# A change to a kernel

A Trainium2 kernel in Tile. Each change is traced through the code before it is run; then its result is given, and at the end why.

## The inputs

From the reference program:

~~~python
D_MODEL = 1024
BATCH = 1
SEQ = 1024
DEPTH = 1
DEC_BATCH = 1
DEC_SEQ = 1024
PAST_LEN = 128
HEAD_DIM = 64
N_HEADS = 8
N_KV = 2
GROUP = N_HEADS // N_KV
ATT_WIDTH = N_HEADS * HEAD_DIM
KV_WIDTH = N_KV * HEAD_DIM
GM_HEADS = 8
GM_HD = 64
GM_WIDTH = GM_HEADS * GM_HD
MIX_WIDTH = ATT_WIDTH + GM_WIDTH
IN_WIDTH = ATT_WIDTH + 2 * KV_WIDTH + 2 * GM_WIDTH
BLK = 128
WINDOW = 128
CHUNK = 128
N_BUCKETS = 32
MAX_DIST = 128
D_FF = int(math.ceil(8 * D_MODEL / 3 / 256) * 256)
EPS = 1e-6
NEG = -1e30
kernel_name = "hymba_style_window_gqa_gmlp_encoder"
_drawn_inputs = setup_inputs
def setup_inputs(seed: int = 0) -> dict:
    key = jax.random.key(seed)
    ks = jax.random.split(key, 20)
    f = jnp.float32
    nrm = lambda k, shape, s: jax.random.normal(k, shape, f) * s
    L = DEPTH
    return {
        "x_prompt": nrm(ks[0], (BATCH, SEQ, D_MODEL), 1.0),
        "x_sample": nrm(ks[1], (DEC_BATCH, DEC_SEQ, D_MODEL), 1.0),
        "rel_bias_table": nrm(ks[2], (N_BUCKETS, N_HEADS), 0.5),
        "norm1": 1.0 + nrm(ks[3], (L, D_MODEL), 0.05),
        "w_in": nrm(ks[4], (L, D_MODEL, IN_WIDTH), D_MODEL ** -0.5),
        "q_gain": 1.0 + nrm(ks[5], (L, HEAD_DIM), 0.05),
        "k_gain": 1.0 + nrm(ks[6], (L, HEAD_DIM), 0.05),
        "sink": nrm(ks[7], (L, N_HEADS), 0.5),
        "v_gain": 1.0 + nrm(ks[8], (L, GM_WIDTH), 0.05),
        "w_s": nrm(ks[9], (L, GM_HEADS, CHUNK, CHUNK), CHUNK ** -0.5),
        "b_s": 1.0 + nrm(ks[10], (L, GM_HEADS, CHUNK), 0.1),
        "attn_out_gain": 1.0 + nrm(ks[11], (L, ATT_WIDTH), 0.05),
        "gmlp_out_gain": 1.0 + nrm(ks[12], (L, GM_WIDTH), 0.05),
        "w_o": nrm(ks[13], (L, MIX_WIDTH, D_MODEL), MIX_WIDTH ** -0.5),
        "norm2": 1.0 + nrm(ks[14], (L, D_MODEL), 0.05),
        "w_gate": nrm(ks[15], (L, D_MODEL, D_FF), D_MODEL ** -0.5),
        "w_up": nrm(ks[16], (L, D_MODEL, D_FF), D_MODEL ** -0.5),
        "w_down": nrm(ks[17], (L, D_FF, D_MODEL), D_FF ** -0.5),
    }
def setup_inputs(seed=0):
    import zlib
    import numpy as np
    out = dict(_drawn_inputs(seed))
    spreads = {}
    factors = {'sink': 64.0, 'v_gain': 3.129, 'b_s': 3.565}
    for name, (base, spread) in spreads.items():
        noise = np.random.default_rng([zlib.crc32(name.encode()), seed]).standard_normal(out[name].shape)
        drawn = base * np.exp(spread * noise) if base else spread * noise
        out[name] = __import__('jax').numpy.asarray(drawn.astype(out[name].dtype))
    for name, factor in factors.items():
        out[name] = (out[name] * factor).astype(out[name].dtype)
    return out
~~~

## The kernel

This version passes the check below.

~~~python
import math
from contextlib import ExitStack
import concourse.bass as bass
import concourse.tile as tile
from concourse import mybir
from concourse.masks import make_identity
from concourse._compat import with_exitstack
F32 = mybir.dt.float32
F32R = mybir.dt.float32r
F16 = mybir.dt.float16
AF = mybir.ActivationFunctionType
ALU = mybir.AluOpType
AX = mybir.AxisListType
P = 128
D = 1024
KD = D // P
NT = 16
TS = 8
NH = 8
NKV = 2
HD = 64
AW = 512
GW = 512
NF = 22
EPS = 1e-6
NEG = -1e30
SQRT_2_PI = math.sqrt(2.0 / math.pi)
GROUP = 4
FG = 2
@with_exitstack
def kernel_body(
    ctx: ExitStack,
    tc: tile.TileContext,
    xn: bass.AP,
    xT: bass.AP,
    w_in: bass.AP,
    w_o: bass.AP,
    wg: bass.AP,
    wu: bass.AP,
    wd: bass.AP,
    wsT: bass.AP,
    bsT: bass.AP,
    g1: bass.AP,
    go: bass.AP,
    n2: bass.AP,
    qg2: bass.AP,
    kg2: bass.AP,
    sink: bass.AP,
    vg: bass.AP,
    tab: bass.AP,
    onehot: bass.AP,
    out: bass.AP,
):
    nc = tc.nc
    cp = ctx.enter_context(tc.tile_pool(name="cp", bufs=1))
    sm = ctx.enter_context(tc.tile_pool(name="sm", bufs=4))
    big = ctx.enter_context(tc.tile_pool(name="big", bufs=4))
    k4p = ctx.enter_context(tc.tile_pool(name="k4p", bufs=1))
    psm = ctx.enter_context(tc.tile_pool(name="psm", bufs=4, space=bass.MemoryType.PSUM))
    psx = ctx.enter_context(tc.tile_pool(name="psx", bufs=4, space=bass.MemoryType.PSUM))
    dr = ctx.enter_context(tc.tile_pool(name="dr", bufs=1, space=bass.MemoryType.DRAM))
    slots = {"L": 10, "M": 8, "XL": 3, "XN": 3, "S": 11}
    def k4(tag, name, shape=(P, D), dt=F32):
        return k4p.tile(list(shape), dt, tag=tag, name=name, bufs=slots[tag])
    def h16(name, shape=(P, KD, 512), dt=F32R):
        return big.tile(list(shape), dt, tag="h16", name=name)
    def small(name, w, bufs=2, dt=F32):
        return sm.tile([P, w], dt, tag=f"s_{name}", name=name, bufs=bufs)
    def mm(name, shape):
        return psm.tile(list(shape), F32, tag="mm", name=name)
    def xx(name, shape):
        return psx.tile(list(shape), F32, tag="xx", name=name)
    def split(hi, lo, src):
        nc.scalar.copy(hi, src)
        nc.vector.tensor_sub(lo, src, hi.bitcast(F32))
    def split_gain(hi, lo, src, gain):
        nc.scalar.mul(hi, src, gain)
        nc.vector.scalar_tensor_tensor(lo, src, gain, hi.bitcast(F32), ALU.mult, ALU.subtract)
    load = nc.sync.dma_start
    store = nc.sync.dma_start
    ident = cp.tile([P, P], F32, name="ident")
    make_identity(nc, ident)
    nhalf = cp.tile([P, 16], F32, name="nhalf")
    nc.gpsimd.memset(nhalf, -0.5)
    phalf = cp.tile([P, 2], F32, name="phalf")
    nc.gpsimd.memset(phalf, 0.5)
    ones = k4("S", "ones", (P, P))
    nc.gpsimd.memset(ones, 1.0)
    def const(name, shape, src):
        t = cp.tile(list(shape), F32, name=name)
        nc.scalar.dma_start(t, src)
        return t
    g1s = const("g1s", [P, KD], g1)
    qgs = const("qgs", [P, 1], qg2)
    kgs = const("kgs", [P, 1], kg2)
    sks = const("sks", [P, NH], sink.to_broadcast([P, NH]))
    gos = const("gos", [P, KD], go)
    bss = const("bss", [P, NH], bsT)
    qg8 = cp.tile([P, 1], F32, name="qg8")
    nc.vector.tensor_scalar_mul(qg8, qgs, 1.0 / math.sqrt(HD))
    def rsqrt_mean(name, ms, w, eps):
        t = small(name + "_e", w)
        nc.vector.tensor_scalar_add(t, ms, eps)
        r = small(name + "_r", w)
        nc.gpsimd.tensor_tensor(r, t, nhalf[:, :w], ALU.pow)
        return r
    mix_a = [dr.tile([P, AW], F32, name=f"mix_a{t}") for t in range(NT)]
    mix_g = [dr.tile([P, GW], F32, name=f"mix_g{t}") for t in range(NT)]
    x1_d = [dr.tile([P, D], F32, name=f"x1_d{t}") for t in range(NT)]
    t_d = [[dr.tile([P, 4, 512], F32, name=f"t_d{s}_{i}") for i in range(7)] for s in range(2)]
    act_d = [dr.tile([P, NF // 2, 2, 512], F32, name=f"act_d{i}") for i in range(7)]
    wt_d = [dr.tile([P, NF // 2, 512], F32, name=f"wt_d{i}") for i in range(2)]
    SKEW = 640
    row_d = dr.tile([NH, P * SKEW + P], F32, name="row_d")
    rstd1 = [cp.tile([P, 1], F32, name=f"rstd1_{t}") for t in range(NT)]
    w_in_v = w_in.rearrange("(k p) c -> p k c", p=P)
    wq_hi = h16("wq_hi")
    wq_lo = h16("wq_lo")
    wkv = h16("wkv", (P, 2, KD, 256))
    hT = {}
    def split_x(t):
        st = k4("XL", f"xs{t}", (P, KD, P))
        load(st, xT[t])
        hi = k4("S", f"xh{t}", (P, KD, P), F32R)
        lo = k4("S", f"xl{t}", (P, KD, P), F32R)
        split(hi, lo, st)
        hT[t] = lambda k, hi=hi, lo=lo: (hi[:, k, :], lo[:, k, :])
    def calc_rstd1(t):
        xt = k4("XN", f"xn{t}")
        load(xt, xn[t])
        ms = small("x_ms", 1)
        nc.scalar.activation(xt, xt, AF.Square, scale=1.0 / 32.0, accum_out=ms)
        e = small("x_e", 1)
        nc.vector.tensor_scalar_add(e, ms, EPS)
        nc.gpsimd.tensor_tensor(rstd1[t], e, nhalf[:, :1], ALU.pow)
    def mm3(ps, x, w_hi, w_lo, first, last):
        xh, xl = x
        nc.tensor.matmul(ps, xh, w_hi, start=first, stop=False)
        nc.tensor.matmul(ps, xh, w_lo, start=False, stop=False)
        nc.tensor.matmul(ps, xl, w_hi, start=False, stop=last)
    def load_wq(k):
        st = k4("XN", f"wq{k}", (P, AW))
        load(st, w_in_v[:, k, 0:AW])
        split_gain(wq_hi[:, k, :], wq_lo[:, k, :], st, g1s[:, k : k + 1])
    def load_wkv(k0):
        st = k4("XN", f"wkv{k0}", (P, 4, 256))
        load(st, w_in_v[:, k0 : k0 + 4, AW : AW + 256])
        for j in range(4):
            k = k0 + j
            split_gain(wkv[:, 0, k, :], wkv[:, 1, k, :], st[:, j, :], g1s[:, k : k + 1])
    pq0 = [mm(f"pq{t}", [P, AW]) for t in range(GROUP)]
    his, los = [], []
    for k in range(KD):
        load_wq(k)
        if k % 2 == 0:
            st = k4("XL", f"xs_s{k}", (P, 2, GROUP, P))
            lo = k4("L", f"xl_s{k}", (P, 2, GROUP, P), F32R)
            hi = k4("M", f"xh_s{k}", (P, 2, GROUP, P), F32R)
            his.append(hi)
            los.append(lo)
        j = k % 2
        load(st[:, j], xT[0:GROUP, :, k, :].rearrange("t p j -> p t j"))
        split(hi[:, j], lo[:, j], st[:, j])
        for t in range(GROUP):
            mm3(pq0[t], (hi[:, j, t, :], lo[:, j, t, :]), wq_hi[:, k, :], wq_lo[:, k, :], k == 0, k == KD - 1)
    for t in range(GROUP):
        hT[t] = lambda k, t=t: (his[k // 2][:, k % 2, t, :], los[k // 2][:, k % 2, t, :])
    for k0 in (0, 4):
        load_wkv(k0)
    tabs = cp.tile([NKV * 16 + 1, NH], F32, name="tabs")
    nc.gpsimd.memset(tabs, NEG)
    nc.scalar.dma_start(tabs[0:32, :], tab)
    oh = k4("S", "oh", (33, 512))
    nc.scalar.dma_start(oh, onehot)
    ps_row = xx("ps_row", [NH, 512])
    nc.tensor.matmul(ps_row, tabs, oh, start=True, stop=True)
    rows = k4("S", "rows", (NH, 512))
    nc.vector.tensor_copy(rows, ps_row)
    store(
        bass.AP(
            tensor=row_d.tensor,
            offset=row_d.offset,
            ap=[[P * SKEW + P, NH], [SKEW + 1, P], [1, 512]],
        ),
        rows[:, None, :].to_broadcast([NH, P, 512]),
    )
    bias = h16("bias", (P, NH, 384), F32)
    load(
        bias,
        bass.AP(
            tensor=row_d.tensor,
            offset=row_d.offset + 127,
            ap=[[SKEW, P], [P * SKEW + P, NH], [1, 384]],
        ),
    )
    junk = k4("S", "junk", (P, KD, P))
    vss = cp.tile([P, 2], F32, name="vss")
    nc.gpsimd.memset(vss, 0.0)
    nc.scalar.activation(junk, wkv[:, 0, :, P:256].bitcast(F32), AF.Square, accum_out=vss[:, 0:1])
    ps_v = xx("ps_v", [P, 2])
    nc.tensor.matmul(ps_v, ones, vss, start=True, stop=True)
    vtot = cp.tile([P, 1], F32, name="vtot")
    nc.vector.tensor_scalar_add(vtot, ps_v[:, 0:1], 1e-37)
    sv = cp.tile([P, 1], F32, name="sv")
    isv = cp.tile([P, 1], F32, name="isv")
    nc.gpsimd.tensor_tensor(sv, vtot, nhalf[:, :1], ALU.pow)
    nc.gpsimd.tensor_tensor(isv, vtot, phalf[:, :1], ALU.pow)
    nc.vector.tensor_scalar_mul(sv, sv, 512.0)
    nc.vector.tensor_scalar_mul(isv, isv, 1.0 / 512.0)
    kT = {}
    vS = {}
    def seq_tiles(s):
        kT[s] = [[k4("L", f"k{c}{s}_{v}", (P, TS * P), F32R) for v in range(NKV)] for c in "hl"]
        vS[s] = k4("L", f"v{s}", (P, TS, 2, P), F16)
    qT = {}
    live = {}
    def proj_pieces(t):
        s, i = divmod(t, TS)
        if t < GROUP:
            pq = pq0[t]
        else:
            pq = mm(f"pq{t}", [P, AW])
            for k in range(KD):
                mm3(pq, hT[t](k), wq_hi[:, k, :], wq_lo[:, k, :], k == 0, k == KD - 1)
                yield
        r1 = rstd1[t]
        qk = k4("S", f"qk{t}")
        live[t] = qk
        nc.scalar.mul(qk[:, 0:AW], pq, r1)
        pkv = mm(f"pkv{t}", [P, 256])
        for k in range(KD):
            mm3(pkv, hT[t](k), wkv[:, 0, k, :], wkv[:, 1, k, :], k == 0, k == KD - 1)
            if k % 2:
                yield
        nc.scalar.mul(qk[:, AW : AW + P], pkv[:, 0:P], r1)
        rs = small("rs", 1)
        nc.vector.tensor_mul(rs, r1, sv)
        nc.scalar.mul(vS[s][:, i, 0, :], pkv[:, P:256], rs)
        nc.vector.scalar_tensor_tensor(
            vS[s][:, i, 1, :], pkv[:, P:256], rs, vS[s][:, i, 0, :], ALU.mult, ALU.subtract
        )
        yield
    def qk_norm(t):
        qk = live[t]
        sq = k4("XN", f"sq{t}")
        nc.scalar.activation(sq[:, 0:640], qk[:, 0:640], AF.Square, scale=0.125)
        ss = small("qk_ss", 10)
        nc.vector.tensor_reduce(ss, sq[:, 0:640].rearrange("p (h d) -> p h d", d=HD), AX.X, ALU.add)
        live[t] = (qk, rsqrt_mean("qk", ss, 10, EPS))
    def qk_scale(t):
        qk, rqk = live[t]
        kd = qk[:, 640:896].rearrange("p (v c d) -> p v c d", v=NKV, c=2)
        nc.vector.tensor_tensor(
            kd,
            qk[:, AW : AW + P].rearrange("p (v d) -> p v d", v=NKV)[:, :, None, :].to_broadcast([P, NKV, 2, HD]),
            rqk[:, 8:10][:, :, None, None].to_broadcast([P, NKV, 2, HD]),
            ALU.mult,
        )
        qd = qk[:, 0:AW].rearrange("p (h d) -> p h d", h=NH)
        nc.vector.tensor_tensor(qd, qd, rqk[:, 0:8][:, :, None].to_broadcast([P, NH, HD]), ALU.mult)
    def qk_transpose(t):
        s, i = divmod(t, TS)
        qk = live.pop(t)[0]
        pk = mm(f"pk{t}", [P, NKV, P])
        for v in range(NKV):
            nc.tensor.transpose(pk[:, v, :], qk[:, 640 + v * P : 640 + (v + 1) * P], ident)
        for v in range(NKV):
            split_gain(
                kT[s][0][v][:, i * P : (i + 1) * P],
                kT[s][1][v][:, i * P : (i + 1) * P],
                pk[:, v, :],
                kgs,
            )
        qt = k4("S", f"qt{t}", (P, NH, P), F32R)
        pt = mm(f"pt{t}", [P, NH // 2, P])
        for j in range(NH // 2):
            nc.tensor.transpose(pt[:, j, :], qk[:, j * P : (j + 1) * P], ident)
        pairs = qt.rearrange("p (a b) t -> p a b t", b=2)
        for b in range(2):
            rows, other = slice(b * HD, b * HD + HD), slice((1 - b) * HD, (2 - b) * HD)
            nc.scalar.mul(pairs[rows, :, b, :], pt[rows], qg8[rows])
            nc.vector.scalar_tensor_tensor(
                pairs[other, :, b, :], pt[rows], qg8[rows], pairs[rows, :, b, :].bitcast(F32), ALU.mult, ALU.subtract
            )
        qT[t] = qt
    class Attn:
        def __init__(self, t):
            self.t = t
            self.s, self.i = divmod(t, TS)
            self.lo_b, hi_b = max(self.i - 1, 0), min(self.i + 1, TS - 1)
            self.nb = hi_b - self.lo_b + 1
            self.W = self.nb * P
            self.off = (self.lo_b - self.i + 1) * P
            self.mx = small("mx", NH)
            self.sums = small("sums", NH)
            self.prs = {}
            self.pTs = {}
        def scores(self, h):
            t, W = self.t, self.W
            hp, j = divmod(h, 2)
            if j == 0:
                self.prs[hp] = k4("M", f"sc{t}_{hp}", (P, 2, 384))
            sc = self.prs[hp]
            v = h // 4
            ps = xx(f"ps{t}_{h}", [P, 384])
            keys = slice(self.lo_b * P, self.lo_b * P + W)
            nc.tensor.matmul(ps[:, :W], qT[t][:, h, :], kT[self.s][0][v][:, keys], start=True, stop=False)
            nc.tensor.matmul(ps[:, :W], qT[t][:, h, :], kT[self.s][1][v][:, keys], start=False, stop=True)
            nc.vector.tensor_tensor_reduce(
                out=sc[:, j, :W],
                in0=ps[:, :W],
                in1=bias[:, h, self.off : self.off + W],
                scale=1.0,
                scalar=NEG,
                op0=ALU.add,
                op1=ALU.max,
                accum_out=self.mx[:, h : h + 1],
            )
            if j == 1:
                nm = small("nm", 2)
                nc.vector.tensor_scalar_mul(nm, self.mx[:, h - 1 : h + 1], -1.0)
                for j in range(2):
                    nc.scalar.activation(
                        sc[:, j, :W],
                        sc[:, j, :W],
                        AF.Exp,
                        bias=nm[:, j : j + 1],
                        accum_out=self.sums[:, h - 1 + j : h + j],
                    )
        def norm(self):
            ab = small("ab", 16)
            m = small("m", NH)
            nc.vector.tensor_max(m, self.mx, sks)
            nc.vector.tensor_sub(ab[:, 0:8], self.mx, m)
            nc.vector.tensor_sub(ab[:, 8:16], sks, m)
            nc.scalar.activation(ab, ab, AF.Exp)
            self.ab = ab
        def norm2(self):
            ab = self.ab
            den = small("den", NH)
            nc.vector.tensor_mul(den, self.sums, ab[:, 0:8])
            nc.vector.tensor_add(den, den, ab[:, 8:16])
            nc.vector.reciprocal(den, den)
            self.f = small("f", NH)
            nc.vector.scalar_tensor_tensor(self.f, ab[:, 0:8], isv, den, ALU.mult, ALU.mult)
        def turn(self, h):
            t, W = self.t, self.W
            if h % 2 == 0:
                self.pT = k4("M", f"pT{t}_{h}", (P, 2, 2, 384), F16)
            sc = self.prs[h // 2]
            pt = xx(f"ptr{t}_{h}", [P, 384])
            for b in range(self.nb):
                nc.tensor.transpose(pt[:, b * P : (b + 1) * P], sc[:, h % 2, b * P : (b + 1) * P], ident)
            pT = self.pT[:, h % 2]
            nc.scalar.copy(pT[:, 0, :W], pt[:, :W])
            nc.vector.tensor_sub(pT[:, 1, :W], pt[:, :W], pT[:, 0, :W])
            self.pTs[h] = pT
        def pv(self, h):
            if h == 0:
                self.po = mm(f"po{self.t}", [P, NH, HD])
            pT = self.pTs.pop(h)
            v = h // 4
            for b in range(self.nb):
                vh = vS[self.s][:, self.lo_b + b, 0, v * HD : (v + 1) * HD]
                vl = vS[self.s][:, self.lo_b + b, 1, v * HD : (v + 1) * HD]
                bs = slice(b * P, (b + 1) * P)
                nc.tensor.matmul(self.po[:, h, :], pT[:, 0, bs], vh, start=b == 0, stop=False)
                nc.tensor.matmul(self.po[:, h, :], pT[:, 0, bs], vl, start=False, stop=False)
                nc.tensor.matmul(self.po[:, h, :], pT[:, 1, bs], vh, start=False, stop=b == self.nb - 1)
        def finish(self):
            t = self.t
            o = k4("S", f"o{t}", (P, 2, AW))
            nc.vector.tensor_tensor(
                o[:, 0].rearrange("p (h d) -> p h d", h=NH),
                self.po,
                self.f[:, :, None].to_broadcast([P, NH, HD]),
                ALU.mult,
            )
            ms = small("a_ms", 1)
            nc.scalar.activation(o[:, 1], o[:, 0], AF.Square, scale=1.0 / math.sqrt(AW), accum_out=ms)
            self.o, self.ra = o, rsqrt_mean("a", ms, 1, EPS)
        def finish2(self):
            o = self.o
            nc.vector.tensor_scalar_mul(o[:, 0], o[:, 0], self.ra)
            store(mix_a[self.t], o[:, 0])
    wgl = {}
    def load_gw(nm_, c0):
        hi = h16(f"w{nm_}_hi")
        lo = h16(f"w{nm_}_lo")
        wgl[nm_] = (hi, lo)
        for k0 in range(0, KD, 2):
            st = k4("XL", f"st{nm_}{k0}", (P, 2, 512))
            load(st, w_in_v[:, k0 : k0 + 2, c0 : c0 + 512])
            for j in range(2):
                k = k0 + j
                split_gain(hi[:, k, :], lo[:, k, :], st[:, j, :], g1s[:, k : k + 1])
    pxg = {}
    def gm_pieces(t, z):
        nm_ = ("gv", "gu")[z]
        if z == 0:
            pxg[t] = k4("S", f"xg{t}", (P, 2, GW))
        ps = mm(f"p{nm_}{t}", [P, GW])
        for k in range(KD):
            mm3(ps, hT[t](k), wgl[nm_][0][:, k, :], wgl[nm_][1][:, k, :], k == 0, k == KD - 1)
            yield
        nc.scalar.mul(pxg[t][:, z], ps, rstd1[t])
        yield
    def run(it, n=None):
        while n is None or n > 0:
            if next(it, "end") == "end":
                return False
            if n is not None:
                n -= 1
        return True
    seq_tiles(0)
    for t in range(GROUP):
        calc_rstd1(t)
    for t in range(GROUP):
        run(proj_pieces(t))
        qk_norm(t)
        if t >= 1:
            qk_scale(t - 1)
            qk_transpose(t - 1)
    split_x(GROUP)
    calc_rstd1(GROUP)
    prev = done = None
    for n in range(NT + 1):
        if n + 4 == TS:
            seq_tiles(1)
        nxt = n + 3
        filler = iter(())
        if n == NT - 3:
            load_gw("gv", 1280)
        if GROUP <= nxt < NT:
            filler = proj_pieces(nxt)
        elif n in (NT - 2, NT - 1):
            filler = gm_pieces(n - (NT - 2), 0)
        cur = Attn(n) if n < NT else None
        for h in range(NH):
            if prev is not None:
                prev.turn(h)
            if cur is not None:
                cur.scores(h)
            run(filler, 2)
            if prev is not None and h > 0:
                prev.pv(h - 1)
            if h == 1:
                if prev is not None:
                    prev.norm2()
                if GROUP - 1 <= nxt - 1 < NT:
                    qk_scale(nxt - 1)
            if h == 2 and done is not None:
                done.finish2()
            if h == 3 and GROUP - 1 <= nxt - 1 < NT:
                qk_transpose(nxt - 1)
            if h == 4 and n >= 1:
                if nxt + 1 < NT:
                    split_x(nxt + 1)
                    calc_rstd1(nxt + 1)
                elif nxt + 1 < NT + 2:
                    split_x(nxt + 1 - NT)
        run(filler)
        if GROUP <= nxt < NT:
            qk_norm(nxt)
        if cur is not None:
            cur.norm()
        if prev is not None:
            prev.pv(NH - 1)
            prev.finish()
        if cur is not None:
            qT.pop(n - 1, None)
        prev, done = cur, prev
    done.finish2()
    load_gw("gu", 768)
    ws_hi = k4("L", "ws_hi", (P, NH, P), F32R)
    ws_lo = k4("L", "ws_lo", (P, NH, P), F32R)
    st = k4("XL", "ws_st", (P, NH, P))
    load(st, wsT)
    split(ws_hi, ws_lo, st)
    vgs = k4("XN", "vgs", (P, GW))
    nc.scalar.dma_start(vgs, vg.to_broadcast([P, GW]))
    grp = {}
    def gm_chain(t):
        gi, c = divmod(t, GROUP)
        if c == 0:
            grp[gi] = (
                [k4("L", f"u{gi}_{c}", (P, 2, GW)) for c in range(2)],
                [k4("L", f"vh{gi}_{c}", (P, 4, GROUP, HD), F32R) for c in range(2)],
                [k4("L", f"vl{gi}_{c}", (P, 4, GROUP, HD), F32R) for c in range(2)],
            )
        us, vh, vl = grp[gi]
        xg = pxg.pop(t)
        tt = k4("S", f"tt{t}", (P, 2, GW))
        nc.scalar.activation(tt, xg, AF.Square)
        nc.vector.tensor_scalar(tt, tt, 0.044715 * SQRT_2_PI, SQRT_2_PI, ALU.mult, ALU.add)
        nc.vector.tensor_mul(tt, tt, xg)
        nc.scalar.activation(tt, tt, AF.Tanh)
        u2 = us[c // 2][:, c % 2, :]
        nc.vector.scalar_tensor_tensor(xg[:, 0], tt[:, 0], 1.0, xg[:, 0], ALU.add, ALU.mult)
        nc.vector.scalar_tensor_tensor(u2, tt[:, 1], 1.0, xg[:, 1], ALU.add, ALU.mult)
        ms = small("v_ms", 1)
        nc.scalar.activation(tt[:, 0], xg[:, 0], AF.Square, scale=1.0 / math.sqrt(GW), accum_out=ms)
        rv = rsqrt_mean("v", ms, 1, 4.0 * EPS)
        nc.vector.scalar_tensor_tensor(xg[:, 0], xg[:, 0], rv, vgs, ALU.mult, ALU.mult)
        for z in range(2):
            src = xg[:, 0, z * 256 : (z + 1) * 256].rearrange("p (h d) -> p h d", h=4)
            split(vh[z][:, :, c, :], vl[z][:, :, c, :], src)
    def gm_group(gi):
        us, vh, vl = grp[gi]
        for h in range(NH):
            ps = xx(f"sg{gi}_{h}", [P, GROUP, HD])
            z, j = divmod(h, 4)
            vhh, vll = vh[z][:, j], vl[z][:, j]
            nc.tensor.matmul(ps, ws_hi[:, h, :], vhh, start=True, stop=False)
            nc.tensor.matmul(ps, ws_hi[:, h, :], vll, start=False, stop=False)
            nc.tensor.matmul(ps, ws_lo[:, h, :], vhh, start=False, stop=True)
            for c2 in range(2):
                u2 = us[c2][:, :, h * HD : (h + 1) * HD]
                nc.vector.scalar_tensor_tensor(
                    u2, ps[:, c2 * 2 : c2 * 2 + 2, :], bss[:, h : h + 1], u2, ALU.add, ALU.mult
                )
        for c in range(GROUP):
            t = gi * GROUP + c
            g = us[c // 2][:, c % 2, :]
            jk = k4("S", f"gj{t}", (P, GW))
            ms = small("g_ms", 1)
            nc.scalar.activation(jk, g, AF.Square, scale=1.0 / math.sqrt(GW), accum_out=ms)
            rg = rsqrt_mean("g", ms, 1, 4.0 * EPS)
            nc.vector.tensor_scalar_mul(jk, g, rg)
            store(mix_g[t], jk)
    wo_hi, wo_lo = [], []
    def load_wo(k):
        tag = "M" if k < 4 else "L"
        lo = k4(tag, f"wol{k}", (P, D), F32R)
        st = k4("XN", f"wos{k}")
        load(st, w_o[k * P : (k + 1) * P, :])
        hi = k4(tag, f"woh{k}", (P, D), F32R)
        split_gain(hi, lo, st, gos[:, k : k + 1])
        wo_hi.append(hi)
        wo_lo.append(lo)
    for t in range(NT):
        if t + 1 < NT and t >= 1:
            split_x(t + 1)
        if t >= 2:
            run(gm_pieces(t, 0))
        if t >= 4 and t % GROUP == 0:
            gm_group(t // GROUP - 1)
        run(gm_pieces(t, 1))
        if 8 <= t < 12:
            load_wo(t - 8)
        gm_chain(t)
    n2b = k4("S", "n2b")
    nc.scalar.dma_start(n2b, n2.to_broadcast([P, D]))
    h2 = {}
    st_b = {}
    def o_turn(t):
        mx_ = k4("XL", f"mix{t}")
        load(mx_[:, 0:AW], mix_a[t])
        load(mx_[:, AW:D], mix_g[t])
        xt = k4("XN", f"xr{t}")
        load(xt, xn[t])
        mh = k4("S", f"mh{t}", (P, KD, P), F32R)
        ml = k4("S", f"ml{t}", (P, KD, P), F32R)
        for z in range(2):
            pt = xx(f"pm{t}_{z}", [P, 4, P])
            for j in range(4):
                k = z * 4 + j
                nc.tensor.transpose(pt[:, j, :], mx_[:, k * P : (k + 1) * P], ident)
            split(mh[:, z * 4 : z * 4 + 4, :], ml[:, z * 4 : z * 4 + 4, :], pt)
        st_b[t] = (xt, mh, ml)
    def o_proj(t):
        xt, mh, ml = st_b[t]
        pss = [mm(f"pw{t}_{z}", [P, 512]) for z in range(2)]
        for k0 in (0, 4):
            for z in range(2):
                sl = slice(z * 512, (z + 1) * 512)
                for k in range(k0, k0 + 4):
                    mm3(pss[z], (mh[:, k, :], ml[:, k, :]), wo_hi[k][:, sl], wo_lo[k][:, sl], k == 0, k == KD - 1)
        for z in range(2):
            sl = slice(z * 512, (z + 1) * 512)
            nc.vector.tensor_add(xt[:, sl], pss[z], xt[:, sl])
        store(x1_d[t], xt)
        xs = k4("S", f"xs{t}")
        ms = small("x1_ms", 1)
        nc.scalar.activation(xs, xt, AF.Square, scale=1.0 / 32.0, accum_out=ms)
        r2 = rsqrt_mean("x1", ms, 1, EPS)
        nc.vector.scalar_tensor_tensor(xs, xt, r2, n2b, ALU.mult, ALU.mult)
        st_b[t] = xs
    hfs = {}
    def o_h2(t):
        s, i = divmod(t, TS)
        half, q = divmod(i, 4)
        xs = st_b.pop(t)
        hf = k4("S", f"hf{t}", (P, KD, P))
        for z in range(2):
            pt = xx(f"ph{t}_{z}", [P, 4, P])
            for j in range(4):
                k = z * 4 + j
                nc.tensor.transpose(pt[:, j, :], xs[:, k * P : (k + 1) * P], ident)
            nc.scalar.copy(hf[:, z * 4 : z * 4 + 4, :], pt)
        cs = slice(q * P, (q + 1) * P)
        if half == 0:
            hfs[t] = hf
            store(t_d[s][B11][:, :, cs], hf[:, 0:4, :])
            store(t_d[s][B21][:, :, cs], hf[:, 4:8, :])
            return
        h0 = hfs.pop(t - 4)
        b11, b21, b12, b22 = h0[:, 0:4, :], h0[:, 4:8, :], hf[:, 0:4, :], hf[:, 4:8, :]
        store(t_d[s][B22][:, :, cs], b22)
        ta = k4("L", f"ta{t}", (P, 2, 4, P))
        tb = k4("L", f"tb{t}", (P, 2, 4, P))
        nc.vector.tensor_sub(ta[:, 0], b12, b11)
        nc.vector.tensor_sub(ta[:, 1], b22, ta[:, 0])
        nc.vector.tensor_sub(tb[:, 0], b22, b12)
        nc.vector.tensor_sub(tb[:, 1], b21, ta[:, 1])
        for op, src in ((T1, ta[:, 0]), (T2, ta[:, 1]), (T3, tb[:, 0]), (T4, tb[:, 1])):
            store(t_d[s][op][:, :, cs], src)
    B11, T2, B21, T3, T1, T4, B22 = range(7)
    tops = [None] * 7
    def load_top(s, i):
        if i < 4:
            tile_ = h16(f"top{s}_{i}", (P, 2, 4, 512))
            parts = [(tile_[:, 0, 2 * z : 2 * z + 2, :], tile_[:, 1, 2 * z : 2 * z + 2, :]) for z in range(2)]
        else:
            parts = []
            for z in range(2):
                tag = "XN" if i == 6 and z == 1 else "L"
                parts.append(tuple(k4(tag, f"top{s}_{i}_{z}{c}", (P, 2, 512), F32R) for c in "hl"))
        for z in range(2):
            st = k4("XL", f"tst{s}_{i}_{z}", (P, 2, 512))
            load(st, t_d[s][i][:, 2 * z : 2 * z + 2, :])
            split(parts[z][0], parts[z][1], st)
        tops[i] = lambda k: (parts[k // 2][0][:, k % 2, :], parts[k // 2][1][:, k % 2, :])
    o_turn(0)
    gm_group(NT // GROUP - 1)
    for k in range(4, 8):
        load_wo(k)
    order = [s * TS + q + 4 * h for s in range(2) for q in range(4) for h in range(2)]
    o_turn(order[1])
    for n, t in enumerate(order):
        o_proj(t)
        if n + 2 < NT:
            o_turn(order[n + 2])
        if n >= 1:
            o_h2(order[n - 1])
        if 9 <= n < 13:
            load_top(0, n - 9)
    o_h2(order[-1])
    for i in range(4, 7):
        load_top(0, i)
    raws, wops, ssum = {}, {}, {}
    mats = [(s, p, m) for s in range(2) for p in range(NF // 2) for m in range(2)]
    def load_raw(key):
        s, p, m = key
        w = (wg, wu)[m]
        raws[key] = []
        for c in range(2):
            r = k4("XL", f"raw{s}_{p}_{m}_{c}", (P, KD, P))
            load(r, w[2 * p + c])
            raws[key].append(r)
    def prep_op(key, i):
        nm = "_".join(map(str, key))
        r0, r1 = raws[key]
        a11, a12, a21, a22 = r0[:, 0:4, :], r0[:, 4:8, :], r1[:, 0:4, :], r1[:, 4:8, :]
        if i == 1:
            ssum[key] = k4("S", f"ss{nm}", (P, 2, 4, P))
            nc.vector.tensor_add(ssum[key][:, 0], a21, a22)
            nc.vector.tensor_sub(ssum[key][:, 1], ssum[key][:, 0], a11)
        elif i == 3:
            s3 = k4("S", f"st{nm}", (P, 2, 4, P))
            nc.vector.tensor_sub(s3[:, 0], a11, a21)
            nc.vector.tensor_sub(s3[:, 1], a12, ssum[key][:, 1])
            ssum[key, 1] = s3
        src = (
            a11,
            i == 1 and ssum[key][:, 1],
            a12,
            i == 3 and ssum[key, 1][:, 0],
            i == 4 and ssum[key][:, 0],
            a22,
            i == 6 and ssum[key, 1][:, 1],
        )[i]
        op = k4("M", f"op{nm}_{i}", (P, 2, 4, P), F32R)
        split(op[:, 0], op[:, 1], src)
        wops[key, i] = op
    def product(key, i, ps, first, last):
        op = wops.pop((key, i))
        for k in range(4):
            th, tl = tops[i](k)
            more = dict(skip_group_check=not first)
            nc.tensor.matmul(ps, op[:, 0, k, :], th, start=first and k == 0, stop=False, **more)
            nc.tensor.matmul(ps, op[:, 0, k, :], tl, start=False, stop=False, **more)
            nc.tensor.matmul(ps, op[:, 1, k, :], th, start=False, stop=last and k == 3, **more)
    gates = {}
    def matrix(key, nxt):
        s, p, m = key
        nm = "_".join(map(str, key))
        bank = (mm, xx)[m]
        if m == 0:
            gates[s, p] = [k4("S", f"g{s}_{p}_{c}", (P, 2, 512)) for c in range(2)]
        g0, g1 = gates[s, p]
        ua = k4("S", f"ua{nm}", (P, 2, 512))
        ub = k4("S", f"ub{nm}", (P, 2, 512))
        u2, p7, p5 = ua[:, 0], ub[:, 0], ub[:, 1]
        def prep(i):
            if nxt is not None:
                prep_op(nxt, i)
        def gate(dst, src):
            nc.scalar.activation(dst, src, AF.Silu)
        def up(g, src):
            nc.vector.tensor_mul(g, src, g)
        out_ = gate if m == 0 else up
        pa = bank(f"pa{nm}", [P, 512])
        product(key, 0, pa, True, True)
        nc.scalar.copy(u2, pa)
        prep(0)
        pb = bank(f"pb{nm}", [P, 512])
        product(key, 1, pb, True, True)
        prep(1)
        nc.vector.tensor_add(u2, pb, u2)
        product(key, 2, pa, False, True)
        out_(g0[:, 0], pa)
        prep(2)
        pc = bank(f"pc{nm}", [P, 512])
        product(key, 3, pc, True, True)
        nc.scalar.copy(p7, pc)
        prep(3)
        pd = bank(f"pd{nm}", [P, 512])
        product(key, 4, pd, True, True)
        nc.scalar.copy(p5, pd)
        prep(4)
        nc.vector.tensor_add(p7, p7, u2)
        product(key, 5, pc, False, True)
        c21, c12, c22 = (g1[:, 0], g0[:, 1], g1[:, 1]) if m == 0 else (ua[:, 1], u2, p7)
        nc.vector.tensor_add(c21, pc, u2)
        out_(g1[:, 0], c21)
        prep(5)
        product(key, 6, pd, False, True)
        nc.vector.tensor_add(c22, p7, p5)
        out_(g1[:, 1], c22)
        prep(6)
        nc.vector.tensor_add(c12, pd, u2)
        out_(g0[:, 1], c12)
        if m == 1:
            del gates[s, p]
            sa = k4("S", f"sa{s}_{p}", (P, 2, 512))
            sb = k4("S", f"sb{s}_{p}", (P, 2, 512))
            nc.vector.tensor_add(sa[:, 0], g0[:, 1], g1[:, 1])
            nc.vector.tensor_sub(sa[:, 1], sa[:, 0], g0[:, 0])
            nc.vector.tensor_sub(sb[:, 0], g0[:, 0], g0[:, 1])
            nc.vector.tensor_sub(sb[:, 1], g1[:, 0], sa[:, 1])
            acts = (g0[:, 0], sa[:, 1], g1[:, 0], sb[:, 0], sa[:, 0], g1[:, 1], sb[:, 1])
            for i, a in enumerate(acts):
                store(act_d[i][:, p, s, :], a)
    load_raw(mats[0])
    for i in range(7):
        prep_op(mats[0], i)
    for n, key in enumerate(mats):
        nxt = mats[n + 1] if n + 1 < len(mats) else None
        if nxt is not None:
            load_raw(nxt)
        matrix(key, nxt)
        if n == len(mats) // 2 - 1:
            for i in range(7):
                load_top(1, i)
    wsrc = {}
    def wd_block(p, j, z):
        c = 2 * p + j
        return wd[c * P : (c + 1) * P, z * 512 : (z + 1) * 512]
    def down_prep(i, p):
        st = k4("XL", f"as{i}_{p}", (P, 2, 512))
        load(st, act_d[i][:, p])
        ah = k4("S", f"ah{i}_{p}", (P, 2, 512), F32R)
        al = k4("S", f"al{i}_{p}", (P, 2, 512), F32R)
        wa = k4("XN", f"wa{i}_{p}", (P, 2, 512))
        w, x = wa[:, 0], wa[:, 1]
        if i == 0:
            load(w, wd_block(p, 0, 0))
        elif i == 2:
            load(w, wd_block(p, 1, 0))
        elif i == 6:
            load(w, wd_block(p, 1, 1))
        elif i == 1:
            wb = k4("L", f"wb{i}_{p}", (P, 512))
            load(x, wd_block(p, 0, 1))
            load(wb, wd_block(p, 0, 0))
            load(w, wd_block(p, 1, 1))
            nc.vector.tensor_sub(x, x, wb)
            store(wt_d[0][:, p, :], x)
            nc.vector.tensor_sub(w, w, x)
            store(wt_d[1][:, p, :], w)
        elif i == 3:
            load(w, wd_block(p, 1, 1))
            load(x, wd_block(p, 0, 1))
            nc.vector.tensor_sub(w, w, x)
        elif i == 4:
            load(w, wt_d[0][:, p, :])
        elif i == 5:
            load(w, wd_block(p, 1, 0))
            load(x, wt_d[1][:, p, :])
            nc.vector.tensor_sub(w, w, x)
        wop = k4("M", f"wop{i}_{p}", (P, 2, 512), F32R)
        split(wop[:, 0], wop[:, 1], w)
        split(ah, al, st)
        return ah, al, wop
    def down_mm(banks, ops, first, last, more):
        ah, al, wop = ops
        for b in range(8):
            s, q = divmod(b, 4)
            cs = slice(q * P, (q + 1) * P)
            ps = banks[b]
            kw = dict(skip_group_check=more)
            nc.tensor.matmul(ps, ah[:, s, cs], wop[:, 0], start=first, stop=False, **kw)
            nc.tensor.matmul(ps, ah[:, s, cs], wop[:, 1], start=False, stop=False, **kw)
            nc.tensor.matmul(ps, al[:, s, cs], wop[:, 0], start=False, stop=last, **kw)
    def x1_block(b, h, z, nm):
        s, q = divmod(b, 4)
        t = s * TS + h * 4 + q
        y = k4("L", f"y{nm}_{b}", (P, 512))
        sl = slice(z * 512, (z + 1) * 512)
        load(y, x1_d[t][:, sl])
        return y, out[t][:, sl]
    ub = h16("ub", (P, 8, 512), F32)
    vb = h16("vb", (P, 8, 512), F32)
    plan = [0, 2, 1, 3, 5, 4, 6]
    steps = [(i, p) for i in plan for p in range(NF // 2)]
    ready = down_prep(*steps[0])
    banks = None
    for n, (i, p) in enumerate(steps):
        ops = ready
        if n + 1 < len(steps):
            ready = down_prep(*steps[n + 1])
        more = i in (2, 5, 6)
        if p == 0 and not more:
            banks = [(mm, xx)[b // 4](f"pd{i}_{b}", [P, 512]) for b in range(8)]
        down_mm(banks, ops, p == 0 and not more, p == NF // 2 - 1, more)
        if p < NF // 2 - 1:
            continue
        for b in range(8):
            u, v, ps = ub[:, b], vb[:, b], banks[b]
            if i == 0:
                nc.scalar.copy(u, ps)
            elif i == 1:
                nc.vector.tensor_add(u, ps, u)
            elif i == 3:
                nc.vector.tensor_add(v, ps, u)
            else:
                h, z = {2: (0, 0), 5: (1, 0), 4: (1, 1), 6: (0, 1)}[i]
                y, dst = x1_block(b, h, z, i)
                if i in (5, 6):
                    nc.vector.tensor_add(y, y, u)
                elif i == 4:
                    nc.vector.tensor_add(y, y, v)
                nc.vector.tensor_add(y, ps, y)
                store(dst, y)
_OUT_SHAPE = (NT, P, D)
def _bucket_onehot():
    import numpy as np
    rel = np.arange(512) - 255
    half, exact, md = 16, 8, 128
    ret = (rel > 0).astype(np.int32) * half
    n = np.abs(rel)
    large = exact + (
        np.log(np.maximum(n, 1).astype(np.float32) / exact) / np.log(md / exact) * (half - exact)
    ).astype(np.int32)
    large = np.minimum(large, half - 1)
    b = ret + np.where(n < exact, n, large)
    oh = np.zeros((33, 512), np.float32)
    band = n <= 128
    oh[b[band], np.nonzero(band)[0]] = 1.0
    oh[32, ~band] = 1.0
    return oh
def _layout(inputs):
    import numpy as np
    a = {k: np.asarray(v) for k, v in inputs.items()}
    x = np.concatenate([a["x_prompt"], a["x_sample"]], axis=1).reshape(NT, P, D)
    xT = x.reshape(NT, P, KD, P).transpose(0, 3, 2, 1)
    def cols(w):
        return w[0].reshape(KD, P, NF, P).transpose(2, 1, 0, 3)
    def per_part(v):
        return v.reshape(-1, P).T
    arrays = [
        ("xn", x),
        ("xT", xT),
        ("w_in", a["w_in"][0]),
        ("w_o", a["w_o"][0]),
        ("wg", cols(a["w_gate"])),
        ("wu", cols(a["w_up"])),
        ("wd", a["w_down"][0]),
        ("wsT", a["w_s"][0].transpose(2, 0, 1)),
        ("bsT", a["b_s"][0].T),
        ("g1", per_part(a["norm1"])),
        ("go", per_part(np.concatenate([a["attn_out_gain"], a["gmlp_out_gain"]], axis=1))),
        ("n2", a["norm2"].reshape(1, D)),
        ("qg2", np.concatenate([a["q_gain"]] * 2, axis=1).reshape(P, 1)),
        ("kg2", np.concatenate([a["k_gain"]] * 2, axis=1).reshape(P, 1)),
        ("sink", a["sink"].reshape(1, NH)),
        ("vg", a["v_gain"].reshape(1, GW)),
        ("tab", a["rel_bias_table"]),
        ("onehot", _bucket_onehot()),
    ]
    return [(n, np.ascontiguousarray(v)) for n, v in arrays]
def kernel(**inputs):
    import concourse.bacc as _bacc
    import concourse.tile as _tile
    from concourse import mybir as _mybir
    from concourse.bass_utils import run_bass_kernel_spmd as _run
    nc = _bacc.Bacc("TRN2", target_bir_lowering=False, num_devices=1)
    arrays, args = {}, []
    for name, a in _layout(inputs):
        arrays[f"in_{name}_dram"] = a
        args.append(
            nc.dram_tensor(f"in_{name}_dram", a.shape, _mybir.dt.from_np(a.dtype), kind="ExternalInput").ap()
        )
    args.append(nc.dram_tensor("out_0_dram", _OUT_SHAPE, F32, kind="ExternalOutput").ap())
    with _tile.TileContext(nc) as tc:
        kernel_body(tc, *args)
    r = _run(nc, [arrays], core_ids=[0])
    y = r.results[0]["out_0_dram"].reshape(2, 1, TS * P, D)
    return y[0], y[1]
~~~

## The check

Each version is built for the chip and then run in the instruction-level simulator with its race detector on. The run must end, and the outputs must be finite and agree with the reference within bounds. A version can fail by a data race, a semaphore race, a deadlock, NaN or inf, wrong values, a read of memory that it has not written, or a refusal by the build. The simulator fills memory that was never written with NaN and refuses most reads of bytes that still belong to an earlier tile. Tile gives a tile its slot at its first write; tiles of one tag take their slots in the order in which the code first writes them, while other ready work may be reordered; a deadlock over slots is found when the kernel is built.

## Change 1, to the kernel above

~~~diff
--- before.py
+++ after.py
@@ -59,7 +59,7 @@
     psm = ctx.enter_context(tc.tile_pool(name="psm", bufs=4, space=bass.MemoryType.PSUM))
     psx = ctx.enter_context(tc.tile_pool(name="psx", bufs=4, space=bass.MemoryType.PSUM))
     dr = ctx.enter_context(tc.tile_pool(name="dr", bufs=1, space=bass.MemoryType.DRAM))
-    slots = {"L": 10, "M": 8, "XL": 3, "XN": 3, "S": 11}
+    slots = {"L": 12, "M": 8, "XL": 3, "XN": 3, "S": 9}
     def k4(tag, name, shape=(P, D), dt=F32):
         return k4p.tile(list(shape), dt, tag=tag, name=name, bufs=slots[tag])
     def h16(name, shape=(P, KD, 512), dt=F32R):
@@ -109,7 +109,6 @@
     x1_d = [dr.tile([P, D], F32, name=f"x1_d{t}") for t in range(NT)]
     t_d = [[dr.tile([P, 4, 512], F32, name=f"t_d{s}_{i}") for i in range(7)] for s in range(2)]
     act_d = [dr.tile([P, NF // 2, 2, 512], F32, name=f"act_d{i}") for i in range(7)]
-    wt_d = [dr.tile([P, NF // 2, 512], F32, name=f"wt_d{i}") for i in range(2)]
     SKEW = 640
     row_d = dr.tile([NH, P * SKEW + P], F32, name="row_d")
     rstd1 = [cp.tile([P, 1], F32, name=f"rstd1_{t}") for t in range(NT)]
@@ -369,7 +368,7 @@
                 nc.tensor.matmul(self.po[:, h, :], pT[:, 1, bs], vh, start=False, stop=b == self.nb - 1)
         def finish(self):
             t = self.t
-            o = k4("S", f"o{t}", (P, 2, AW))
+            o = k4("L", f"o{t}", (P, 2, AW))
             nc.vector.tensor_tensor(
                 o[:, 0].rearrange("p (h d) -> p h d", h=NH),
                 self.po,
@@ -591,7 +590,7 @@
         s, i = divmod(t, TS)
         half, q = divmod(i, 4)
         xs = st_b.pop(t)
-        hf = k4("S", f"hf{t}", (P, KD, P))
+        hf = k4("L", f"hf{t}", (P, KD, P))
         for z in range(2):
             pt = xx(f"ph{t}_{z}", [P, 4, P])
             for j in range(4):
@@ -624,10 +623,9 @@
         else:
             parts = []
             for z in range(2):
-                tag = "XN" if i == 6 and z == 1 else "L"
-                parts.append(tuple(k4(tag, f"top{s}_{i}_{z}{c}", (P, 2, 512), F32R) for c in "hl"))
+                parts.append(tuple(k4("L", f"top{s}_{i}_{z}{c}", (P, 2, 512), F32R) for c in "hl"))
         for z in range(2):
-            st = k4("XL", f"tst{s}_{i}_{z}", (P, 2, 512))
+            st = k4("XN", f"tst{s}_{i}_{z}", (P, 2, 512))
             load(st, t_d[s][i][:, 2 * z : 2 * z + 2, :])
             split(parts[z][0], parts[z][1], st)
         tops[i] = lambda k: (parts[k // 2][0][:, k % 2, :], parts[k // 2][1][:, k % 2, :])
@@ -637,17 +635,6 @@
         load_wo(k)
     order = [s * TS + q + 4 * h for s in range(2) for q in range(4) for h in range(2)]
     o_turn(order[1])
-    for n, t in enumerate(order):
-        o_proj(t)
-        if n + 2 < NT:
-            o_turn(order[n + 2])
-        if n >= 1:
-            o_h2(order[n - 1])
-        if 9 <= n < 13:
-            load_top(0, n - 9)
-    o_h2(order[-1])
-    for i in range(4, 7):
-        load_top(0, i)
     raws, wops, ssum = {}, {}, {}
     mats = [(s, p, m) for s in range(2) for p in range(NF // 2) for m in range(2)]
     def load_raw(key):
@@ -752,9 +739,22 @@
             acts = (g0[:, 0], sa[:, 1], g1[:, 0], sb[:, 0], sa[:, 0], g1[:, 1], sb[:, 1])
             for i, a in enumerate(acts):
                 store(act_d[i][:, p, s, :], a)
-    load_raw(mats[0])
+    for n, t in enumerate(order):
+        if n == NT - 1:
+            load_raw(mats[0])
+        o_proj(t)
+        if n + 2 < NT:
+            o_turn(order[n + 2])
+        if n >= 1:
+            o_h2(order[n - 1])
+        if 9 <= n < 13:
+            load_top(0, n - 9)
     for i in range(7):
         prep_op(mats[0], i)
+        if i in (4, 5):
+            load_top(0, i)
+    o_h2(order[-1])
+    load_top(0, 6)
     for n, key in enumerate(mats):
         nxt = mats[n + 1] if n + 1 < len(mats) else None
         if nxt is not None:
@@ -763,42 +763,39 @@
         if n == len(mats) // 2 - 1:
             for i in range(7):
                 load_top(1, i)
-    wsrc = {}
-    def wd_block(p, j, z):
-        c = 2 * p + j
-        return wd[c * P : (c + 1) * P, z * 512 : (z + 1) * 512]
+    wds = []
+    def load_wd(p):
+        if p < 4:
+            if p % 2 == 0:
+                wds.append(h16(f"wd{p}", (P, 2, 2, 2, 512), F32))
+                wds.append(wds[-1])
+            blk = wds[p][:, p % 2]
+            parts = [blk[:, 0], blk[:, 1]]
+        else:
+            parts = [k4("L", f"wd{p}_{j}", (P, 2, 512)) for j in range(2)]
+        for j in range(2):
+            c = 2 * p + j
+            load(parts[j], wd[c * P : (c + 1) * P, :].rearrange("p (z d) -> p z d", z=2))
+        wblk[p] = parts
+    wblk = {}
     def down_prep(i, p):
         st = k4("XL", f"as{i}_{p}", (P, 2, 512))
         load(st, act_d[i][:, p])
+        if i == 0:
+            load_wd(p)
+        x1, x2 = wblk[p][0][:, 0], wblk[p][0][:, 1]
+        x3, x4 = wblk[p][1][:, 0], wblk[p][1][:, 1]
         ah = k4("S", f"ah{i}_{p}", (P, 2, 512), F32R)
         al = k4("S", f"al{i}_{p}", (P, 2, 512), F32R)
-        wa = k4("XN", f"wa{i}_{p}", (P, 2, 512))
-        w, x = wa[:, 0], wa[:, 1]
-        if i == 0:
-            load(w, wd_block(p, 0, 0))
-        elif i == 2:
-            load(w, wd_block(p, 1, 0))
-        elif i == 6:
-            load(w, wd_block(p, 1, 1))
-        elif i == 1:
-            wb = k4("L", f"wb{i}_{p}", (P, 512))
-            load(x, wd_block(p, 0, 1))
-            load(wb, wd_block(p, 0, 0))
-            load(w, wd_block(p, 1, 1))
-            nc.vector.tensor_sub(x, x, wb)
-            store(wt_d[0][:, p, :], x)
-            nc.vector.tensor_sub(w, w, x)
-            store(wt_d[1][:, p, :], w)
+        w = {0: x1, 2: x3, 3: x2, 5: x3, 4: x1, 6: x4}.get(i)
+        if i == 1:
+            wt = k4("M", f"wt{p}", (P, 512))
+            w = wt
+            nc.vector.tensor_sub(x1, x2, x1)
+            nc.vector.tensor_sub(w, x4, x1)
+            nc.vector.tensor_sub(x3, x3, w)
         elif i == 3:
-            load(w, wd_block(p, 1, 1))
-            load(x, wd_block(p, 0, 1))
-            nc.vector.tensor_sub(w, w, x)
-        elif i == 4:
-            load(w, wt_d[0][:, p, :])
-        elif i == 5:
-            load(w, wd_block(p, 1, 0))
-            load(x, wt_d[1][:, p, :])
-            nc.vector.tensor_sub(w, w, x)
+            nc.vector.tensor_sub(w, x4, x2)
         wop = k4("M", f"wop{i}_{p}", (P, 2, 512), F32R)
         split(wop[:, 0], wop[:, 1], w)
         split(ah, al, st)
@@ -816,7 +813,7 @@
     def x1_block(b, h, z, nm):
         s, q = divmod(b, 4)
         t = s * TS + h * 4 + q
-        y = k4("L", f"y{nm}_{b}", (P, 512))
+        y = k4("XN", f"y{nm}_{b}", (P, 512))
         sl = slice(z * 512, (z + 1) * 512)
         load(y, x1_d[t][:, sl])
         return y, out[t][:, sl]
~~~

### Trace

1. The hunks, in order.
- `slots`: "L" 10 to 12, "S" 11 to 9; the sum stays 35 slots.
- `wt_d` (two DRAM tiles) goes.
- `finish`: `o{t}` moves from S to L.
- `o_h2`: `hf{t}` moves from S to L.
- `load_top`: for i in 4..6 all parts are in L (part of i = 6 was in XN); staging `tst` moves from XL to XN.
- The o_proj loop moves below `matrix`; `load_raw(mats[0])` runs at n = 15, `load_top(0, 4)` and `(0, 5)` sit among the `prep_op` calls, then `o_h2(order[-1])` and `load_top(0, 6)`.
- `down_prep`: `wd` blocks stay on chip through `load_wd(p)`, in h16 for p < 4 and in L otherwise; Strassen combinations are made in place; `wt{p}` is in M.
- `x1_block`: `y` moves from L to XN.

2. Space. Every k4 slot is sized to at most 1024 fp32, 4096 bytes per partition, and 35 slots remain 35 slots. The `wd{p}` tile `(P, 2, 2, 2, 512)` in h16 is 4096 elements, as is `(P, KD, 512)`. No growth.

3. Does S = 9 suffice in attention? At trip n, h = 3, `qk_transpose(n+2)` writes `qt`. At h = 4 the filler resumes after its 8th yield and writes `qk{n+3}`, then `split_x(n+4)` writes two tiles. Live: qt n, n+1, n+2 (3), qk n+3 (1), xh/xl of n+3 (2) and of n+4 (2): 8. `qk{n+2}` was last read by the transposes before. At n = 15: qt15, xh/xl of 0 and 1, xg0, xg1: 7. The prologue ends with qk3, qt0, qt1, qt2, xh4, xl4: 6. It fits in 9.

4. S in the later phases. Mixer loop at t = 5: two xh/xl pairs, xg and tt or jk, at most 6 or 7. Output projection: n2b, two mh/ml pairs, xs of n and n-1: 7. FFN with m = 1: g0, g1, ua, ub, ss, st, sa, sb: 8. `down_prep` keeps two ah/al pairs: 4. All are under 9.

5. L in attention and mixer. `xl_s` takes 4 and sequence 0 takes 5; the former are last read by `proj_pieces(3)`. Once sequence 1 is written, 5 + 5 for kT and vS. `o{t}` is written in `finish` at the end of trip t+1 and stored at h == 2 of trip t+2, so one is needed and 2 are available. Mixer: ws_hi, ws_lo and 6 tiles per group; `gm_group(gi-1)` comes before the next group's first write. It fits.

6. L in the output projection. `load_wo(4..7)` holds 8 tiles. `o_h2` with half == 1 needs h0, hf, ta, tb: 4. The total is 12 of 12. Does the next hf wait on something after it? It waits for the release of the former hf, whose subtractions and stores precede it in the code. This closes on `h0 = hfs.pop(t - 4)`.

7. The moved tail. order ends 11, 15. At n = 15 no `o_turn` runs, so `load_raw(mats[0])` takes two XL slots without needing a later release. `prep_op` writes M, which held `wol0..3` and `woh0..3`, last read by `o_proj(15)`, already issued. `load_top(0, 4)` and `(0, 5)` take 8 L slots: the wo tiles of k 4..7 are finished, hf11 holds one. Then hf15, ta, tb bring it to 12. `load_top(0, 6)` needs 4: hf11, hf15, ta and tb are all read before. They read `t_d[0]`, written by `o_h2` through t = 7 at trip 8; `o_h2(15)` writes `t_d[1]`. In order.

8. XN staging for `load_top(1, i)` after n = 21: XN has only staging, three slots, and each `st` is released after its split. The 12 old L tops were last read by `matrix` of n = 21, the 4 h16 tops likewise. This place holds.

9. Values of the in-place Strassen operands. plan is [0, 2, 1, 3, 5, 4, 6]. i = 0 reads x1 and i = 2 reads x3 while both are raw. i = 1: x1 becomes x2 - x1, `w` = x4 - x1, x3 becomes x3 - w. These equal the former `wt_d[0]`, `wt_d[1]` and the operand of i = 5. i = 3: `tensor_sub(w, x4, x2)` with w = x2 gives x4 - x2, and x2 has no later reader. i = 5 reads the new x3, i = 4 the new x1, i = 6 x4. Values agree. The source `wd[c * P : ...]` split as z by 512 matches `parts[j]`, `[P, 2, 512]`, and VectorE reads two SBUF inputs starting at partition 0.

10. Slots of `load_wd`. In h16, p = 0 and p = 2 make two tiles, entered twice each in `wds`; p = 1 and p = 3 index the same tiles. With `ub` and `vb` that is 4 of `bufs=4`. The p >= 4 branch: `parts = [k4("L", f"wd{p}_{j}", (P, 2, 512)) for j in range(2)]`. p runs over `range(NF // 2)` = 0..10, so p = 4..10, seven values, two tiles each: 14 L tiles. `slots["L"]` is 12.

11. Can the last two slots come from a release? p = 4..9 write wd4_0 to wd9_1, filling all 12 slots once the tops are released. At step (0, 10) the load into wd10_0 is the thirteenth. An earlier wd tile must be released, and that needs all its accessors. For p = 4: wd4_0 is x1 and x2, last read by `4: x1` at step (4, 4); wd4_1 is x3 and x4, last read by `6: x4` at step (6, 4). Both follow (0, 10).

12. Could those readers be moved ahead? Each reads through `split(wop[:, 0], wop[:, 1], w)` into an M tile. M tiles are first written in code order, and `wop0_10` comes before `wop2_0` and everything after. `wop0_10` takes its value from x1 of wd10_0, which has no slot. So `wop4_4` and `wop6_4` wait on `wop0_10`, it on wd10_0, and wd10_0 on the release that follows them. The cycle is closed on every schedule.

13. Does another L tile free one? `y` went to XN and the old `wb` is gone, so in the down phase L has only wd tiles; the tops of sequence 1 can be released, which gives at most all 12. Fourteen are live together.

14. Rest of the down phase. M: wt and two wop generations fit in 8. `y` in XN rotates over 3, each stored before the next need. `act_d` is stored in `matrix` before `down_prep` loads it. No further fault shows.

15. Weighing. The moves before the down phase hold, the tightest being L at 12 of 12 in step 7. The 14 resident L tiles against 12 slots are certain, independent of timing, and met when the slots are assigned, before any run. Forecast: the build finds a deadlock over the L slots at `load_wd(10)`.

Verdict before the run: it deadlocks (chance of passing: 2 in 100).

### Result

The version deadlocked.

~~~text
DeadlockException: Deadlock detected!
Tile y2_3_15388 (needed by I-15389, InstDMACopy from kernel.py::818) is waiting for a slot of tag 'XN' of pool 'k4p' (bufs=3); all of that tag's slots are held by y2_0_15376, y2_1_15380, y2_2_15384.
Tile wd10_0_14933 (needed by I-14935, InstDMACopy from kernel.py::778) is waiting for a slot of tag 'L' of pool 'k4p' (bufs=12); all of that tag's slots are held by wd4_0_14711, wd4_1_14712, wd5_0_14748, wd5_1_14749, wd6_0_14785, wd6_1_14786, wd7_0_14822, wd7_1_14823, wd8_0_14859, wd8_1_14860, wd9_0_14896, wd9_1_14897.
Tile al2_3_15078 (needed by I-15083, InstTensorTensor from kernel.py::75) is waiting for a slot of tag 'S' of pool 'k4p' (bufs=9); all of that tag's slots are held by ah0_10_14937, ah2_0_14970, ah2_1_15011, ah2_2_15044, ah2_3_15077, al0_10_14938, al2_0_14971, al2_1_15012, al2_2_15045.
Tile as2_6_15174 (needed by I-15175, InstDMACopy from kernel.py::783) is waiting for a slot of tag 'XL' of pool 'k4p' (bufs=3); all of that tag's slots are held by as2_3_15075, as2_4_15108, as2_5_15141.
If the tiles on a line above must be live at the same time, raise bufs= for their tag or give some of them another tag.
  line 913, in kernel: with _tile.TileContext(nc) as tc:
~~~

## Trying a fix

Steps 10 to 12 found this fault: `wd10_0` waits for tag L with bufs=12, while `wd4_0` to `wd9_1` hold all twelve. The XN, S and XL lines follow from that stall. S has room in the down phase for the last two resident tiles.

~~~diff
--- before.py
+++ after.py
@@ -773,5 +773,6 @@
             parts = [blk[:, 0], blk[:, 1]]
         else:
-            parts = [k4("L", f"wd{p}_{j}", (P, 2, 512)) for j in range(2)]
+            tag = "L" if p < 10 else "S"
+            parts = [k4(tag, f"wd{p}_{j}", (P, 2, 512)) for j in range(2)]
         for j in range(2):
             c = 2 * p + j
~~~

L then holds exactly 12 wd tiles, for p = 4..9. In S the two tiles of p = 10 stay resident beside two ah/al pairs, 6 of 9 slots, and the FFN tiles there are all released by earlier code. Slot sizes do not change, since each tile is 4096 bytes per partition. The remaining risk is a fault hidden behind this one in the later down phase, but the operand values and the XN rotation of y trace correctly. Chance of passing: 92 in 100.

The patched version passed the check.

The run confirms that two S tiles for p = 10 remove the deadlock and that values hold in the simulator; the patched version was not run on a chip. The patch cures the fault for the check and keeps every move of the change, giving up two S slots for the down phase, so fewer ah/al pairs can be prepared ahead. Tag M, by step 14, also had room. No hunk was tested alone.

## Why change 1 failed

The rule comes from the code's slot counts and the message: tiles that must be live together may not exceed their tag's slots, wherever their last readers come later than the first tile that does not fit.

Before the change no block of `wd` stayed resident. Each `down_prep` loaded its blocks into a fresh `wa` in XN, with one more in `wb` in L at i = 1, and the two combinations that later steps read went through `wt_d` in DRAM. A slot was therefore free again once its own step had split its operand and, at i = 1, stored the combinations.

On a chip. The build stops while the instructions are being ordered, so no program exists and nothing reaches a chip.

The trace in hindsight. Step 10 decided the case by counting the resident tiles against the slots, step 11 showed that no holder is released in time, and step 12 closed the cycle through the write order of M; all three hold. The patched version keeps the other moves of this change and passes, so the result agrees with steps 3 to 9 and 14 that they fit, although no run tested one of them alone.

To carry over. When a change keeps operands resident instead of reloading them, count every tile of the tag over the whole first pass of the loop, last trip included, and compare it with the tag's slots. Then find whether any holder's last read comes before the first tile that does not fit.
